# A change to a kernel

A Trainium2 kernel in raw Bass. Each change is traced through the code before it is run; then its result is given, and at the end why.

## The inputs

From the reference program:

~~~python
D_MODEL = 1024
BATCH = 1
SEQ = 256
DEPTH = 4
N_MIXERS = 3
N_A = (DEPTH + 2) // 3
N_B = (DEPTH + 1) // 3
N_C = DEPTH // 3
BLOCK = 128
N_META = 16
PAD = BLOCK - N_META
NEG = -1e30
DEEPNORM_ALPHA = (2.0 * DEPTH) ** 0.25
DEEPNORM_BETA = (8.0 * DEPTH) ** -0.25
LN_EPS = 1e-5
RMS_EPS = 1e-6
FOX_HEADS = 16
FOX_HEAD_DIM = 64
FOX_GATE_BIAS = 4.0
SWA_Q_HEADS = 16
SWA_KV_HEADS = 2
SWA_HEAD_DIM = 64
WINDOW = 128
ROPE_THETA = 500000.0
ROPE_DIM = SWA_HEAD_DIM // 4
MLA_HEADS = 16
MLA_Q_LORA = 384
MLA_KV_LORA = 256
MLA_NOPE = 64
MLA_ROPE = 32
MLA_V = 64
MLA_ROPE_THETA = 10000.0
D_FF = 2816
CONV_W = 3
kernel_name = "hybrid_fox_swa_mla_convffn_trunk"
~~~

The reference program's inputs, by name, type and shape:

~~~text
x: float32 [1, 256, 1024]
meta_tokens: float32 [16, 1024]
ln1_g: float32 [4, 1024]
ln1_b: float32 [4, 1024]
ln2_g: float32 [4, 1024]
ln2_b: float32 [4, 1024]
fox_w_in: float32 [2, 1024, 3088]
fox_b_f: float32 [2, 16]
fox_w_o: float32 [2, 1024, 1024]
swa_w_in: float32 [1, 1024, 1280]
swa_sinks: float32 [1, 16]
swa_w_o: float32 [1, 1024, 1024]
mla_w_a: float32 [1, 1024, 672]
mla_g_q: float32 [1, 384]
mla_g_kv: float32 [1, 256]
mla_w_uq: float32 [1, 384, 1536]
mla_w_ukv: float32 [1, 256, 2048]
mla_w_o: float32 [1, 1024, 1024]
ffn_w_in: float32 [4, 1024, 5632]
ffn_conv_w: float32 [4, 3, 5632]
ffn_conv_b: float32 [4, 5632]
ffn_w_out: float32 [4, 2816, 1024]
~~~

## The kernel

This version passes the check below. Parts that the changes do not touch are left out, as marked.

~~~python
from contextlib import ExitStack
import numpy as np
import concourse.bass as bass
from concourse import mybir
F32 = mybir.dt.float32
F32R = mybir.dt.float32r
ALU = mybir.AluOpType
ACT = mybir.ActivationFunctionType
P = 128
D = 1024
DC = D // P
SEQ = 256
N_META = 16
# ... lines 14 to 19 left out
HEADS = 16
HD = 64
ROPE_DIM = HD // 4
WINDOW = 128
Q_LORA, KV_LORA, MLA_ROPE = 384, 256, 32
# ... lines 25 to 32 left out
AHEAD = RING - 1
BANKS = 4
X_PARTS = 2
ROW = 320
PAIRS = HEADS // 2
CHUNKS = ((0, N_META), (N_META, N_META + P), (N_META + P, T))
SCOL = (0, 16, 160, 432)
SW = SCOL[3]
PCOL = (0, P, 3 * P)
# ... lines 42 to 45 left out
K_ROWS = {"fox": HD + 1, "swa": HD, "mla": HD + MLA_ROPE}
SCALE = {"fox": HD ** -0.5, "swa": HD ** -0.5, "mla": (HD + MLA_ROPE) ** -0.5}
class Stage:
    def __init__(self, name, panels, units, body=None, banks=BANKS):
        self.name, self.panels, self.units, self.banks = name, panels, units, banks
        self.body = body or len(panels)
        self.turns = len(panels) // self.body
        self.body_units = units // self.turns
    def new_units(self, j):
        before = {u for p in self.panels[:j] for u, _, _ in p}
# ... lines 56 to 68 stand in the diff
    return Stage(name, [[(3 * j + u, t, k) for u, t, k in one] for j in range(DC)], 3 * DC, 4)
# ... lines 70 to 76 stand in the diff
    u = p = 0
    layers = []
    for kind in KINDS:
        stages = {}
        for s in MIXER[kind] + FFN:
            stages[s.name] = (s, u, p)
            u += s.units
            p += len(s.panels)
        layers.append(stages)
    return layers, u, p
LAYERS, N_UNITS, _ = plan()
# ... lines 88 to 104 left out
CONST, N_CONST = const_columns()
INITS = 7
def build_program(nc, x, weights, consts, out):
    with ExitStack() as ctx:
        def sb(name, shape, dt=F32):
            return ctx.enter_context(nc.sbuf_tensor(name, shape, dt))
        def sem(name):
            return ctx.enter_context(nc.semaphore(name))
# ... lines 113 to 117 left out
        with nc.sbuf_tensor("keys", [P, HEADS, T], F32) as keys:
            pass
        hid2 = sb("hid2", [P, 2, FC - FA, ROW], F32R)[:, :, :, 0:T]
        queries = sb("queries", [P, HEADS, T])
        q_rope = sb("q_rope", [P, 4, T])
# ... lines 123 to 134 left out
        gated = sb("gated", [P, T])
# ... lines 136 to 139 left out
        ps = ctx.enter_context(nc.psum_tensor("ps", [P, 8, 512], F32))
# ... lines 141 to 153 left out
        panel_done, bank_free = sem("panel_done"), sem("bank_free")
# ... lines 155 to 161 left out
        taken, scored, masked, negated = sem("taken"), sem("scored"), sem("masked"), sem("negated")
# ... lines 163 to 165 left out
        v_turned, v_copied = sem("v_turned"), sem("v_copied")
        ones_row, decay_moved = sem("ones_row"), sem("decay_moved")
        gate_done, gate_act, decay_done = sem("gate_done"), sem("gate_act"), sem("decay_done")
        swapped, roped, rope_key = sem("swapped"), sem("roped"), sem("rope_key")
# ... lines 170 to 174 left out
        dve_own, act_own, pool_own = sem("dve_own"), sem("act_own"), sem("pool_own")
        class Own:
# ... lines 177 to 188 left out
            def link(self, ins):
                ins.then_inc(self.s, 1)
                self.k += 1
                value = self.i * self.per + (self.off + self.k) if self.looping else self.base + self.k
                self.eng.wait_ge(self.s, value)
        def bank(p, n=BANKS):
            return ps[:, p % n, 0:T]
# ... lines 196 to 205 left out
        def turns(eng, n, emit, first=0):
# ... lines 207 to 213 left out
        def _(sp):
# ... lines 215 to 236 left out
        def _(pe):
            def panel(s, u0, p0, i, j, rhs, ready, t0):
                pn = i * s.body + (p0 + j)
                b = bank(p0 + j, s.banks)[:, t0:T]
                if not (isinstance(pn, int) and pn < s.banks):
                    pe.wait_ge(bank_free, pn - (s.banks - 1))
                tiles = s.panels[j]
                new = set(s.new_units(j))
                for n, (u, t, k) in enumerate(tiles):
                    un = i * s.body_units + (u0 + u)
                    first = u in new
                    if first:
                        pe.wait_ge(lo_ready, un + 1)
                        new.discard(u)
                    if ready is not None and j == 0 and isinstance(i, int) and i == 0:
                        ready(k)
                    slot = (u0 + u) % RING
                    whi, wlo = w_hi[slot][:, t * P:(t + 1) * P], w_lo[slot][:, t * P:(t + 1) * P]
                    xhi, xlo = (x_part[:, t0:T] for x_part in rhs(k))
                    m = pe.matmul(b, whi, xhi, start=n == 0, stop=False)
                    if first and not (isinstance(un, int) and un == 0):
                        m.then_inc(w_used, 1)
                    pe.matmul(b, whi, xlo, start=False, stop=False)
                    m = pe.matmul(b, wlo, xhi, start=False, stop=n == len(tiles) - 1)
                m.then_inc(panel_done, 1)
            def leading_panels(s, u0, p0, rhs, ready, count, t0):
                for k in range(DC):
                    ready(k)
                    for j in range(count):
                        b, slot = bank(p0 + j)[:, t0:T], (u0 + j) % RING
                        if k == 0:
                            if p0 + j >= BANKS:
                                pe.wait_ge(bank_free, p0 + j - (BANKS - 1))
# ... lines 270 to 277 left out
                        if k == DC - 1:
                            m.then_inc(panel_done, 1)
            def gemm(layer, name, rhs, ready=None, after=None, lead=0, straight=False):
                s, u0, p0 = LAYERS[layer][name]
                t0 = LAST_FROM.get(name, 0) if layer == DEPTH - 1 else 0
                def turn(i):
                    for j in range(s.body):
                        if isinstance(i, int) and i == 0 and j < lead:
                            if j == 0:
                                leading_panels(s, u0, p0, rhs, ready, lead, t0)
                        else:
                            panel(s, u0, p0, i, j, rhs, ready, t0)
                        if after is not None:
                            after(i, j)
                if straight:
                    for i in range(s.turns):
                        turn(i)
                elif lead:
                    turn(0)
                    turns(pe, s.turns, turn, first=1)
                else:
                    turns(pe, s.turns, turn)
# ... lines 300 to 303 left out
            def from_latent(first):
                return lambda k: (hid_hi[:, LAT + first + k, :], hid_lo[:, LAT + first + k, :])
            def from_hidden(k):
                return hidden(0, k), hidden(1, k)
            def norm_ready(n):
                return lambda k: pe.wait_ge(h_ready, 8 * n + k + 1)
            n_v = [0]
            def turn_value(m, where):
                b = ps[:, where]
                for ch in (2, 0, 1):
                    a, e = ch * P, min(T, (ch + 1) * P)
                    t = pe.transpose(b[0:e - a, ch * P:(ch + 1) * P], v_t(m)[:, a:e], ident)
# ... lines 316 to 333 stand in the diff
                if hn >= 2:
                    pe.wait_ge(pt_copied, h0 + hn - 1)
                b, pr = ps[:, 4 + hn % 2], probs[:, hn % 4]
                def one(col, ch, key, keys_n=P):
                    q = CHUNKS[ch][1] - CHUNKS[ch][0]
                    c0 = PCOL[ch] + key
                    return pe.transpose(b[0:keys_n, col:col + q], pr[0:q, c0:c0 + keys_n], ident[0:q, 0:q])
                one(PT1 + TAIL - P, 1, P)
                one(PTW - P, 2, 2 * P, TAIL)
                one(0, 0, 0)
                one(N_META, 1, 0)
                one(N_META + P, 2, 0)
                one(PT1 + TAIL, 2, P).then_inc(transposed, 1)
            def mix(a, kind, m):
                pe.wait_ge(pt_copied, HEADS * a + 2 * m + 2)
                pe.wait_ge(o_split, PAIRS * a + m)
                for n, (t, lo, c0) in enumerate(((0, 0, 0), (1, P, PT1), (2, 2 * P, PT2))):
                    for s in range(2):
                        hn = 2 * m + s
                        col = (hn // 8 if kind == "swa" else hn) * HD
                        ins = pe.matmul(ps[HD * s:HD * s + HD, 6, lo:T], v_tok[:, t, col:col + HD],
                                        probs_t[:, s, c0:c0 + T - lo], start=n == 0, stop=n == 2)
                ins.then_inc(mixed, 1)
            def output(n, stage, rhs, ready=None, lead=0):
                p0 = LAYERS[n // 2][stage][2]
                def after(i, j):
                    if (i, j) == (0, lead or 1):
                        pe.wait_ge(bank_free, p0 + 1)
                        pe.matmul(ps[:, 5, 0:T], ones, h[:, 0, :], start=True, stop=True).then_inc(shift_sum, 1)
# ... lines 363 to 368 left out
                pe.wait_ge(bank_free, p0 + 8)
                pe.matmul(ps[:, 5, 0:T], ones, h[:, 7, :], start=False, stop=True).then_inc(mean_done, 1)
                pe.wait_ge(squared, 8 * n + 8)
                pe.matmul(ps[:, 6, 0:T], ones, squares[:, 1, :], start=False, stop=True).then_inc(sq_mean_done, 1)
                if n < 2 * DEPTH - 1:
                    slot = LAYERS[(n + 1) // 2][NEXT[n]][1] % RING
                    pe.wait_ge(hi_ready, LAYERS[(n + 1) // 2][NEXT[n]][1] + 1)
# ... lines 376 to 378 left out
            n_swap = [0]
            n_fox = 0
            for a, kind in enumerate(KINDS):
                nr = norm_ready(2 * a)
                if kind == "fox":
                    pv, (sq, uq, pq) = LAYERS[a]["v"][2], LAYERS[a]["qk"]
                    def value(m):
                        pe.wait_ge(bank_free, pv + m + 1)
                        if m >= 2:
                            pe.wait_ge(v_copied, n_v[0] + m - 1)
# ... lines 389 to 403 left out
                    def pair_panel(j):
                        if j % 2 == 0 and j >= 2:
                            pe.wait_ge(taken, HEADS * n_fox + j)
                        panel(sq, uq, pq, 0, j, from_h, None, 0)
                    for m in range(PAIRS + 1):
# ... lines 409 to 411 left out
                        if m:
                            pe.wait_ge(taken, HEADS * n_fox + 2 * m)
                            pe.wait_ge(bank_free, pq + 2 * m)
# ... lines 415 to 421 left out
                        if m == 2:
                            pe.wait_ge(v_copied, n_v[0])
# ... lines 424 to 430 left out
                    n_fox += 1
                elif kind == "swa":
                    perm = c("perm_swa")
                    gemm(a, "vk", from_h, nr, lead=2)
                    sq, uq, pq = LAYERS[a]["q"]
                    pv = LAYERS[a]["vk"][2]
                    def swap(src, done):
                        pe.wait_ge(bank_free, done)
# ... lines 439 to 451 stand in the diff
                            turn(a, 2 * m - 6)
                            turn(a, 2 * m - 5)
                        if 1 <= m <= PAIRS:
                            swap(queries[:, m - 1, :], pq + m)
# ... lines 456 to 461 stand in the diff
                    n_v[0] += 1
# ... lines 463 to 469 stand in the diff
                            pe.wait_ge(lat_sq, k + 1)
                            pe.matmul(ps[:, 5 if k < 3 else 6, 0:T], ones, y[:, k % 4, :],
                                      start=k in (0, 3), stop=k in (2, 4)).then_inc(lat_sum, 1)
                    def swap(src, done):
                        pe.wait_ge(bank_free, done)
                        pe.wait_ge(roped, n_swap[0])
                        pe.matmul(ps[:, 7, 0:T], perm, src, start=True, stop=True).then_inc(swapped, 1)
                        n_swap[0] += 1
# ... lines 478 to 519 stand in the diff
                    if k == 0:
                        pe.wait_ge(masked, HEADS * (a + 1))
                        pe.wait_ge(bank_free, LAYERS[a]["o"][2])
                    if k == 2:
                        turn(a, HEADS - 2)
                        turn(a, HEADS - 1)
                    if k == 5:
                        mix(a, kind, PAIRS - 1)
                    pe.wait_ge(o_split, PAIRS * a + k + 1)
# ... lines 529 to 532 left out
        def _(act):
            own = Own(act, act_own)
# ... lines 535 to 540 left out
            def units_of(layer, name, i, j):
                s, u0, _ = LAYERS[layer][name]
                for u in s.new_units(j):
                    first = u0 + u + AHEAD
# ... lines 545 to 549 left out
            def gemm(layer, name, evac=None, links=0, straight=False):
                s, _, p0 = LAYERS[layer][name]
                def turn(i):
                    own.turn(i, links)
                    for j in range(s.body):
                        for u in units_of(layer, name, i, j):
                            split_hi(u)
                        if evac is not None:
                            evac(i, j, i * s.body + (p0 + j))
                if straight:
                    for i in range(s.turns):
                        turn(i)
                else:
                    turns(act, s.turns, turn)
                own.turned(s.turns)
            n_v = [0]
            def copy_value(m, where):
                act.wait_ge(v_turned, n_v[0] + m + 1)
                b = ps[:, where]
                act.activation(v_tok[0:16, 2, m * P:(m + 1) * P], b[0:16, 2 * P:3 * P], ACT.Copy)
                act.activation(v_tok[:, 0:2, m * P:(m + 1) * P],
                               b[:, 0:2 * P].rearrange("p (c n) -> p c n", c=2), ACT.Copy).then_inc(v_copied, 1)
            def exps(a, kind, hn):
                h0, s = HEADS * a, hn % 2
                act.wait_ge(negated, h0 + hn + 1)
                if hn >= 4:
                    act.wait_ge(transposed, h0 + hn - 3)
                if kind == "swa":
                    a0, _ = CONST["sinks"]
                    act.activation(sink_exp[:, s, :], stats[:, s, 1, :], ACT.Exp, bias=cst[:, a0 + hn:a0 + hn + 1])
                for ch, (lo, hi) in enumerate(CHUNKS):
                    r = hi - lo
                    ins = act.activation(probs[0:r, hn % 4, PCOL[ch]:PCOL[ch] + hi],
                                         scores[0:r, s, SCOL[ch]:SCOL[ch + 1]], ACT.Exp,
                                         bias=stats[0:r, s, 1, ch:ch + 1],
                                         accum_out=stats[0:r, s, 2, ch:ch + 1])
                ins.then_inc(exped, 1)
            def copy_turned(a, hn):
                s = hn % 2
                act.wait_ge(transposed, HEADS * a + hn + 1)
# ... lines 590 to 597 left out
            def split_panel(a, name, j):
                for u in units_of(a, name, 0, j):
                    split_hi(u)
# ... lines 601 to 610 left out
            def output(n, stage):
                def after(i, j, pn):
# ... lines 613 to 645 left out
            for a, kind in enumerate(KINDS):
                if kind == "fox":
                    pq = LAYERS[a]["qk"][2]
# ... lines 649 to 668 left out
                    def take_q(m):
                        act.wait_ge(panel_done, pq + 2 * m + 1)
# ... lines 671 to 707 left out
                else:
                    pa = LAYERS[a]["a"][2]
                    g0 = CONST["rms_g"][0]
                    def open_latent(k):
                        act.wait_ge(panel_done, pa + k + 1)
                        if k >= 4:
                            act.wait_ge(lat_sum, k - 3)
                        act.activation(y[:, k % 4, :], bank(pa + k), ACT.Square).then_inc(lat_sq, 1)
                        act.activation(hid_hi[:, LAT + k, :], bank(pa + k), ACT.Identity,
                                       scale=cst[:, g0 + k:g0 + k + 1]).then_inc(lat_hi, 1)
                    def latent_root(n):
                        act.wait_ge(lat_sum, (3, 5)[n])
                        over = (SCALE["mla"] ** -2, 1.0)[n]
                        act.activation(squares[:, n, :], ps[:, 5 + n, 0:T], ACT.Sqrt,
                                       scale=float(D) / (Q_LORA, KV_LORA)[n] * over,
                                       bias=eps[:, (3, 1)[n]:(4, 2)[n]]).then_inc(lat_std, 1)
                    def after_a(i, j, pn):
                        if j < 5:
# ... lines 726 to 748 stand in the diff
                copy_turned(a, HEADS - 1)
                out_hi(a, PAIRS - 1)
                output(2 * a, "o")
                pu = LAYERS[a]["up"][2]
                def silu(k, slot):
                    act.wait_ge(bank_free, k * 2 + (pu + 1 - 2 * FC * a))
                    act.activation(y[:, 2 * slot, :], y[:, 2 * slot, :], ACT.Silu).then_inc(silu_done, 1)
                def hidden_hi(k, dst):
                    act.wait_ge(gate_mul, k + 1)
                    act.activation(dst, gated[:], ACT.Copy).then_inc(hid_hi_done, 1)
                def up_turn(least):
                    def turn(i):
                        for j in range(4):
# ... lines 762 to 773 left out
                            act.wait_ge(panel_done, i * 4 + (pu + j + 1))
# ... lines 775 to 784 left out
        def _(pool):
            own = Own(pool, pool_own)
            pool.memset(eps[:, 0:1], LN_EPS).then_inc(init_done, 1)
            pool.memset(eps[:, 1:2], RMS_EPS).then_inc(init_done, 1)
            pool.memset(eps[:, 3:4], RMS_EPS * SCALE["mla"] ** -2).then_inc(init_done, 1)
            for buf, value in ((stats, 1.0), (v_tok, 0.0), (probs_t, 0.0), (probs, 0.0)):
                pool.memset(buf[:], value).then_inc(init_done, 1)
            def norm(n, stage):
                _, _, p0 = LAYERS[n // 2][stage]
                for k in range(1, DC - 1):
                    pool.wait_ge(bank_free, p0 + k + 1)
# ... lines 796 to 820 left out
            for a, kind in enumerate(KINDS):
# ... lines 822 to 829 left out
                elif kind == "mla":
                    pool.wait_ge(affine_done, 8 * 2 * a)
                    pool.wait_ge(key_roped, 1)
                    for j in range(4):
                        ins = pool.tensor_copy(keys[64:96, 4 * j:4 * j + 4, :],
# ... lines 835 to 861 left out
        def _(dve):
            own = Own(dve, dve_own)
            copy = dve.tensor_copy
            def tt(out_, a_, b_, op):
                return dve.tensor_tensor(out_, a_, b_, op)
# ... lines 867 to 869 left out
            def split_units(layer, name, i, j):
                s, u0, _ = LAYERS[layer][name]
                for u in s.new_units(j):
                    first = u0 + u + AHEAD
                    if isinstance(i, int) and i * s.body_units + first >= N_UNITS:
                        continue
                    split_lo(i * s.body_units + first, first % RING)
            def gemm(layer, name, evac, links=0, before=None, straight=False):
                s, _, p0 = LAYERS[layer][name]
                def turn(i):
                    if links is not None:
                        own.turn(i, links)
                    for j in range(s.body):
                        split_units(layer, name, i, j)
                        if before is not None:
                            before(i, j)
                        dve.wait_ge(panel_done, i * s.body + (p0 + j + 1))
                        evac(i, j, bank(p0 + j), i * s.body + (p0 + j))
                if straight:
                    for i in range(s.turns):
                        turn(i)
                else:
                    turns(dve, s.turns, turn)
                if links is not None:
                    own.turned(s.turns)
            def keys_at(n):
                return at(keys, n)[0:64]
            def rope(qn, swap_no, cos, sin, dst, rows=P):
                tt(y[0:rows, 0, :], qn[0:rows], cos[0:rows], ALU.mult)
                dve.wait_ge(swapped, swap_no)
                own.link(tt(y[0:rows, 1, :], ps[0:rows, 7, 0:T], sin[0:rows], ALU.mult))
                return tt(dst, y[0:rows, 0, :], y[0:rows, 1, :], ALU.add)
            def mask_scores(a, kind, hn):
# ... lines 903 to 906 left out
                for ch, (lo, hi) in enumerate(CHUNKS):
                    r, cols = hi - lo, slice(SCOL[ch], SCOL[ch + 1])
                    ins = dve.tensor_tensor_reduce(
# ... lines 910 to 914 left out
                if kind == "swa":
                    a0, _ = CONST["sinks"]
# ... lines 917 to 921 left out
            def normalise(a, kind, hn):
# ... lines 923 to 927 left out
                for ch, (lo, hi) in enumerate(CHUNKS):
                    pr = probs[0:hi - lo, hn % 4, PCOL[ch]:PCOL[ch] + hi]
                    ins = dve.tensor_scalar(pr, pr, rinv[0:hi - lo, s, ch:ch + 1], None, ALU.mult)
# ... lines 931 to 934 left out
            def output(n, stage):
# ... lines 936 to 968 left out
                for k in range(DC):
                    if k >= CENTER_DVE:
                        dve.wait_ge(centered, (DC - CENTER_DVE) * n + k - CENTER_DVE + 1)
                    dve.scalar_tensor_tensor(h[:, k, :], h[:, k, :], ln_par[:, n, 0, k:k + 1], rstd[:],
                                             ALU.mult, ALU.mult).then_inc(rescaled, 1)
# ... lines 974 to 978 left out
            for k in range(DC):
                dve.wait_ge(norm_hi, k + 1)
                tt(h_lo[:, k, :], h[:, k, :], h_hi[:, k, :].bitcast(F32), ALU.subtract).then_inc(h_ready, 1)
            for u in range(1, AHEAD):
                split_lo(u, u)
            n_fox, n_swap, n_v = 0, 0, 0
            for a, kind in enumerate(KINDS):
                if kind == "fox":
                    pq = LAYERS[a]["qk"][2]
                    def decay():
# ... lines 989 to 1002 left out
                        dve.tensor_tensor_scan(mag, zero, lnu, 0.0, ALU.mult, ALU.add).then_inc(decay_done, 1)
                    def take_v(i, j, b, pn):
                        m = i * 4 + j
                        if m >= 4:
                            dve.wait_ge(v_turned, n_v + m - 3)
                        copy(v_t(m), b).then_inc(bank_free, 1)
# ... lines 1009 to 1014 left out
                    def take_k(m):
                        dve.wait_ge(panel_done, pq + 2 * m + 2)
                        b = bank(pq + 2 * m + 1, 2)
                        copy(keys_at(2 * m), b[0:64])
                        copy(keys_at(2 * m + 1), b[64:128]).then_inc(bank_free, 2)
                    for m in range(PAIRS + 1):
# ... lines 1021 to 1027 left out
                        if m < PAIRS:
                            split_units(a, "qk", 0, 2 * m)
                            split_units(a, "qk", 0, 2 * m + 1)
                            take_k(m)
                    n_fox += 1
                elif kind == "swa":
                    cos, sin = c("cos_swa"), c("sin_swa")
                    pq = LAYERS[a]["q"][2]
                    def vk_evac(i, j, b, pn):
                        copy(v_t(1) if j == 0 else q_rope[:, 0, :], b).then_inc(bank_free, 1)
                    gemm(a, "vk", vk_evac)
# ... lines 1039 to 1050 stand in the diff
                        rope(qn, base + m + 1, cos, sin, qn).then_inc(roped, 1)
                    for m in range(PAIRS + 2):
                        if m >= 4:
                            out_lo(a, m - 4)
# ... lines 1055 to 1070 stand in the diff
                    g0 = CONST["rms_g"][0]
                    sq, _, pq = LAYERS[a]["qkv"]
                    def latent_rstd(n):
                        dve.wait_ge(lat_std, n + 1)
                        own.link(dve.reciprocal(squares[:, n, :], squares[:, n, :]))
                    def before_a(i, j):
                        if j == 5:
                            latent_rstd(0)
                    def close_latent(i, j, b, pn):
                        if j == 5:
                            copy(gated[:], b).then_inc(bank_free, 1)
                            return
                        dve.wait_ge(lat_hi, j + 1)
                        dve.scalar_tensor_tensor(hid_lo[:, LAT + j, :], b, cst[:, g0 + j:g0 + j + 1],
                                                 hid_hi[:, LAT + j, :].bitcast(F32), ALU.mult,
                                                 ALU.subtract).then_inc(bank_free, 1)
                    q_rstd, kv_rstd = squares[:, 0, :], squares[:, 1, :]
                    gemm(a, "a", close_latent, links=None, before=before_a, straight=True)
                    def rope_key_rows():
                        own.link(tt(scores[0:32, 0, 0:T], gated[0:32, :], cos[0:32], ALU.mult))
                        dve.wait_ge(swapped, base)
                        tt(scores[0:32, 1, 0:T], ps[0:32, 7, 0:T], sin[0:32], ALU.mult).then_inc(roped, 1)
# ... lines 1093 to 1101 stand in the diff
                            r = slice(32 * t, 32 * t + 32)
                            ins = tt(queries[64:96, 4 * m + t, :], y[r, 0, :], y[r, 1, :], ALU.add)
# ... lines 1104 to 1122 stand in the diff
                            if m >= 4:
                                dve.wait_ge(v_turned, n_v + m - 3)
                            tt(v_t(m), b, kv_rstd, ALU.mult).then_inc(bank_free, 1)
                            return
                        dst, by = ((queries, q_rstd), (keys, kv_rstd))[which]
                        tt(dst[0:64, 2 * m, :], b[0:64], by[0:64], ALU.mult)
                        tt(dst[0:64, 2 * m + 1, :], b[64:128], by[64:128], ALU.mult).then_inc(bank_free, 1)
# ... lines 1130 to 1147 stand in the diff
                output(2 * a, "o")
                def conv(i, j, b, pn):
                    idx = i * 4 + j
                    par = conv_par[:, a]
                    col = (lambda w: par[:, idx, w:w + 1]) if isinstance(idx, int) else \
                        (lambda w: par[:, bass.ds(idx, 1), w])
                    yj = y[:, j, :]
                    dve.wait_ge(conv_begun, i * 4 + (2 * FC * a + j + 1))
                    own.link(dve.scalar_tensor_tensor(yj[:, 1:T], b[:, 0:T - 1], col(1), yj[:, 1:T],
                                                      ALU.mult, ALU.add))
                    dve.scalar_tensor_tensor(yj[:, 2:T], b[:, 0:T - 2], col(0), yj[:, 2:T],
                                             ALU.mult, ALU.add).then_inc(bank_free, 1)
# ... lines 1160 to 1164 left out
def units(w, per_unit=1):
    a = panels(w)
    n, _, kt, _ = a.shape
    a = a.reshape(n // per_unit, per_unit, P, kt, P).transpose(0, 2, 1, 3, 4).reshape(n // per_unit, P, -1)
    full = np.zeros((a.shape[0], P, UNIT), a.dtype)
    full[:, :, :a.shape[2]] = a
    return full
# ... lines 1172 to 1179 left out
def layer_units(a, kind, inp):
    j = a // 3
    if kind == "fox":
        w = inp["fox_w_in"][j]
        qk = np.stack([units(w[:, :D]), units(w[:, D:2 * D])], 1).reshape(2 * DC, P, UNIT)
        mixer = [units(w[:, 2 * D:3 * D]), qk, units(inp["fox_w_o"][j])]
    elif kind == "swa":
        w = inp["swa_w_in"][j]
        kd = 2 * HD
        mixer = [units(m) for m in (w[:, D + kd:], w[:, D:D + kd], w[:, :D], inp["swa_w_o"][j])]
    else:
        wa = inp["mla_w_a"][j]
        wide = np.zeros((D, 6 * P), wa.dtype)
        wide[:, :wa.shape[1]] = wa
        uq = inp["mla_w_uq"][j].reshape(Q_LORA, HEADS, HD + MLA_ROPE)
        ukv = inp["mla_w_ukv"][j].reshape(KV_LORA, HEADS, 2 * HD)
        tiles = np.concatenate([panels(uq[:, :, :HD].reshape(Q_LORA, D)), panels(ukv[:, :, :HD].reshape(KV_LORA, D)),
# ... lines 1197 to 1204 stand in the diff
def rope_tables(dim, theta, period):
    inv = (np.float32(theta) ** (-np.arange(0, dim, 2, dtype=np.float32) / np.float32(dim))).astype(np.float32)
    ang = np.arange(T, dtype=np.float32)[:, None] * inv[None, :]
    cos, sin = np.ones((P, T), np.float32), np.zeros((P, T), np.float32)
    perm = np.zeros((P, P), np.float32)
    half = dim // 2
    for p in range(P):
        d = p % period
        if d < dim:
            cos[p] = np.cos(ang[:, d % half])
# ... lines 1215 to 1221 left out
        for ch, (lo, hi) in enumerate(CHUNKS):
# ... lines 1223 to 1227 left out
def const_block(inp):
    block = np.zeros((P, N_CONST), np.float32)
    def put(name, a, rows=P):
        lo, hi = CONST[name]
# ... lines 1232 to 1234 left out
    for name, args in (("swa", (ROPE_DIM, 500000.0, HD)), ("mla", (MLA_ROPE, 10000.0, MLA_ROPE))):
        cos, sin, perm = rope_tables(*args)
# ... lines 1237 to 1252 left out
def kernel(**inputs):
    import concourse.bacc as bacc
    from concourse.bass_utils import run_bass_kernel_spmd
    inp = {k: np.asarray(v) for k, v in inputs.items()}
# ... lines 1257 to 1264 left out
    args = [nc.dram_tensor(n, a.shape, mybir.dt.from_np(a.dtype), kind="ExternalInput").ap()
# ... lines 1266 to 1270 left out
~~~

## The check

Each version is built for the chip and then run in the instruction-level simulator with its race detector on. The run must end, and the outputs must be finite and agree with the reference within bounds. A version can fail by a data race, a semaphore race, a deadlock, NaN or inf, wrong values, a read of memory that it has not written, or a refusal by the build. The simulator fills memory that was never written with NaN and refuses most reads of bytes that still belong to an earlier tile. The race detector takes semaphore waits and drains, with what follows from them, as order. Queue order serves between TensorE's matmuls and transposes, except in the row-tile case below; on another engine it does not order a compute instruction's write after an earlier compute instruction's read, whatever the distance. It also counts as data races, when nothing orders them, two engines on one PSUM bank and 32-partition quadrant, reads included; two matmuls from different row tiles of one tiling mode into one bank and quadrant; and two Pool instructions in which different Q7 cores both read or both write the same 16 partitions, the cores being counted from each operand's start partition. A wait on an engine's compute instruction covers its earlier compute instructions. Most reads of SBUF or PSUM bytes last written under another tensor's name are refused, padding included.

## Change 1, to the kernel above

~~~diff
--- before.py
+++ after.py
@@ -56,13 +56,18 @@
         return sorted({u for u, _, _ in self.panels[j]} - before)
 def whole(name, n, body=None, banks=BANKS):
     return Stage(name, [[(j, k, k) for k in range(DC)] for j in range(n)], n, body, banks)
-def parts(name, n, kt, per_unit):
-    return Stage(name, [[(j // per_unit, (j % per_unit) * kt + k, k) for k in range(kt)]
-                        for j in range(n)], n // per_unit)
 PAIR_TILES = (Q_LORA // P, KV_LORA // P, KV_LORA // P)
+ROPE_AFTER = 2
+RK = Q_LORA // P
 def latent_pairs(name):
-    one = [[(0, sum(PAIR_TILES[:w]) + k, k) for k in range(PAIR_TILES[w])] for w in range(3)]
-    return Stage(name, [[(m, t, k) for _, t, k in p] for m in range(PAIRS) for p in one], PAIRS, banks=2)
+    one = [[(sum(PAIR_TILES[:w]) + k, k) for k in range(PAIR_TILES[w])] for w in range(3)]
+    rope = [[(r * RK + k, k) for k in range(RK)] for r in range(2)]
+    groups = [rope] + [one] * ROPE_AFTER + [rope] + [one] * (PAIRS - ROPE_AFTER)
+    return Stage(name, [[(u, t, k) for t, k in p] for u, g in enumerate(groups) for p in g], PAIRS + 2, banks=2)
+def pair_panel_at(m):
+    return 3 * m + (2 if m < ROPE_AFTER else 4)
+def rope_panel_at(r):
+    return r if r < 2 else 3 * ROPE_AFTER + r
 DOWN_TILES = (8, 7, 7)
 def down(name):
     one = [(u, t, sum(DOWN_TILES[:u]) + t) for u in range(3) for t in range(DOWN_TILES[u])]
@@ -70,7 +75,7 @@
 MIXER = {
     "fox": [whole("v", 8, 4), whole("qk", 16, banks=2), whole("o", 8, 4)],
     "swa": [whole("vk", 2), whole("q", 8, banks=2), whole("o", 8, 4)],
-    "mla": [whole("a", 6), parts("r", 4, 3, 2), latent_pairs("qkv"), whole("o", 8, 4)],
+    "mla": [whole("a", 6), latent_pairs("qkv"), whole("o", 8, 4)],
 }
 FFN = [whole("up", 2 * FC, 4), down("down")]
 def plan():
@@ -316,18 +321,24 @@
                 t.then_inc(v_turned, 1)
             def score(a, kind, hn):
                 h0, s = HEADS * a, hn % 2
-                if kind == "swa":
-                    r = HD * s
-                    q, key = queries[r:r + HD, hn // 2], keys[r:r + HD, hn // 8]
-                else:
-                    q, key = queries[0:K_ROWS[kind], hn], keys[0:K_ROWS[kind], hn]
+                q, key = queries[0:K_ROWS[kind], hn], keys[0:K_ROWS[kind], hn]
                 if hn >= 2:
                     pe.wait_ge(masked, h0 + hn - 1)
                 for ch, (lo, hi) in enumerate(CHUNKS):
-                    hi_q = max(hi, P) if kind == "swa" else hi
-                    m = pe.matmul(ps[0:hi_q - lo, 2 + s, SCOL[ch]:SCOL[ch + 1]], q[:, lo:hi_q], key[:, 0:hi],
+                    m = pe.matmul(ps[0:hi - lo, 2 + s, SCOL[ch]:SCOL[ch + 1]], q[:, lo:hi], key[:, 0:hi],
                                   start=True, stop=True)
                 m.then_inc(scored, 1)
+            def score_pair(a, m):
+                if m:
+                    pe.wait_ge(masked, HEADS * a + 2 * m)
+                for ch, (lo, hi) in enumerate(CHUNKS):
+                    hi_q = max(hi, P)
+                    for s in range(2):
+                        r = HD * s
+                        ins = pe.matmul(ps[0:hi_q - lo, 2 + s, SCOL[ch]:SCOL[ch + 1]],
+                                        queries[r:r + HD, m, lo:hi_q], keys[r:r + HD, m // 4, 0:hi],
+                                        start=True, stop=True)
+                ins.then_inc(scored, 2)
             def turn(a, hn):
                 h0 = HEADS * a
                 pe.wait_ge(normed, h0 + hn + 1)
@@ -439,13 +450,11 @@
                         pe.wait_ge(roped, n_swap[0])
                         pe.matmul(ps[:, 7, 0:T], perm, src, start=True, stop=True).then_inc(swapped, 1)
                         n_swap[0] += 1
-                    swap(q_rope[:, 0, :], pv + 2)
-                    base = n_swap[0]
+                    base = n_swap[0] + 1
                     for m in range(PAIRS + 2):
                         if m >= 2:
                             pe.wait_ge(roped, base + m - 1)
-                            score(a, kind, 2 * m - 4)
-                            score(a, kind, 2 * m - 3)
+                            score_pair(a, m - 2)
                         if m == 3:
                             pe.wait_ge(v_copied, n_v[0] + 1)
                         if m >= 3:
@@ -456,6 +465,7 @@
                         if m < PAIRS:
                             panel(sq, uq, pq, 0, m, from_h, None, 0)
                         if m == 0:
+                            swap(q_rope[:, 0, :], pv + 2)
                             turn_value(1, 4)
                         if m >= 3:
                             mix(a, kind, m - 3)
@@ -463,7 +473,6 @@
                 else:
                     perm = c("perm_mla")
                     pa = LAYERS[a]["a"][2]
-                    pr = LAYERS[a]["r"][2]
                     sq, uq, pq = LAYERS[a]["qkv"]
                     def sum_squares(ks):
                         for k in ks:
@@ -478,42 +487,64 @@
                     def after_a(i, j):
                         if j == 3:
                             sum_squares(range(3))
-                    def after_r(i, j):
-                        if j == 0:
+                        if j == 5:
                             sum_squares((3, 4))
-                            swap(gated[:], pa + 6)
-                        else:
-                            swap(q_rope[:, j - 1, :], pr + j)
+                    def latent_panel(j, first):
+                        panel(sq, uq, pq, 0, j, from_latent(first), None, 0)
+                    def swap_rope(r):
+                        if r >= 2:
+                            pe.wait_ge(v_copied, n_v[0] + r - 1)
+                        swap(y[:, 2 + r % 2, :], pq + rope_panel_at(r) + 1)
+                    base = n_swap[0]
                     gemm(a, "a", from_h, nr, after=after_a, lead=3)
-                    gemm(a, "r", from_latent(0), lambda k: pe.wait_ge(bank_free, pa + k + 1), after=after_r)
-                    swap(q_rope[:, 3, :], pr + 4)
+                    pe.wait_ge(bank_free, pa + 3)
+                    latent_panel(0, 0)
+                    swap(gated[:], pa + 6)
+                    latent_panel(1, 0)
                     pe.wait_ge(bank_free, pa + 5)
                     for m in range(PAIRS + 1):
+                        p = pair_panel_at(m)
+                        if m == 0:
+                            latent_panel(p, 0)
+                            swap_rope(0)
+                        elif m < PAIRS:
+                            latent_panel(p, 0)
                         if m == 1:
-                            pe.wait_ge(roped, n_swap[0])
+                            pe.wait_ge(roped, base + 2)
                             pe.wait_ge(rope_key, 1)
+                        if m == 3:
+                            pe.wait_ge(roped, base + 3)
+                        if m == 5:
+                            pe.wait_ge(roped, base + 4)
+                        if m == 7:
+                            pe.wait_ge(roped, base + 5)
                         if m:
-                            pe.wait_ge(bank_free, pq + 3 * m - 1)
+                            pe.wait_ge(bank_free, pq + pair_panel_at(m - 1) + 2)
                             score(a, kind, 2 * m - 2)
                             score(a, kind, 2 * m - 1)
-                        if m < PAIRS:
-                            panel(sq, uq, pq, 0, 3 * m, from_latent(0), None, 0)
                         if m >= 2:
                             turn(a, 2 * m - 4)
                             turn(a, 2 * m - 3)
                         if m < PAIRS:
-                            panel(sq, uq, pq, 0, 3 * m + 1, from_latent(3), None, 0)
-                            panel(sq, uq, pq, 0, 3 * m + 2, from_latent(3), None, 0)
+                            latent_panel(p + 1, 3)
+                            latent_panel(p + 2, 3)
+                        if m == 0:
+                            swap_rope(1)
+                        if m == ROPE_AFTER - 1:
+                            latent_panel(rope_panel_at(2), 0)
+                            latent_panel(rope_panel_at(3), 0)
+                        if m == ROPE_AFTER:
+                            swap_rope(2)
+                        if m == ROPE_AFTER + 1:
+                            swap_rope(3)
+                        if m:
+                            pe.wait_ge(bank_free, pq + pair_panel_at(m - 1) + 3)
+                            pe.wait_ge(roped, n_swap[0])
+                            if m >= 2:
+                                pe.wait_ge(v_copied, n_v[0] + m - 1)
+                            turn_value(m - 1, 7)
                         if m >= 2:
-                            pe.wait_ge(v_copied, n_v[0] + m - 1)
                             mix(a, kind, m - 2)
-                        if m < PAIRS:
-                            pe.wait_ge(bank_free, pq + 3 * m + 3)
-                            if m:
-                                pe.wait_ge(v_copied, n_v[0] + m)
-                            else:
-                                pe.wait_ge(roped, n_swap[0])
-                            turn_value(m, 7)
                     n_v[0] += 8
                     pe.wait_ge(v_copied, n_v[0])
                 def o_ready(k):
@@ -726,23 +757,25 @@
                             open_latent(j)
                         if j == 4:
                             latent_root(0)
-                    def after_r(i, j, pn):
-                        if j == 0:
-                            latent_root(1)
                     gemm(a, "a", after_a)
-                    gemm(a, "r", after_r)
+                    split_panel(a, "qkv", 0)
+                    latent_root(1)
                     for m in range(PAIRS + 1):
                         if m >= 3:
                             out_hi(a, m - 3)
+                        if m < PAIRS:
+                            split_panel(a, "qkv", pair_panel_at(m))
                         if m:
                             exps(a, kind, 2 * m - 2)
-                            exps(a, kind, 2 * m - 1)
                         if m >= 2:
                             copy_turned(a, 2 * m - 4)
                             copy_turned(a, 2 * m - 3)
-                        if m < PAIRS:
-                            split_panel(a, "qkv", 3 * m)
-                            copy_value(m, 7)
+                        if m:
+                            exps(a, kind, 2 * m - 1)
+                        if m == ROPE_AFTER - 1:
+                            split_panel(a, "qkv", rope_panel_at(2))
+                        if m:
+                            copy_value(m - 1, 7)
                     n_v[0] += 8
                 out_hi(a, PAIRS - 2)
                 copy_turned(a, HEADS - 2)
@@ -1039,12 +1072,13 @@
                     dve.wait_ge(bank_free, LAYERS[a]["vk"][2] + 2)
                     n_swap += 1
                     n_v += 1
-                    own.link(rope(q_rope[:, 0, :], n_swap, cos, sin, q_rope[:, 0, :]))
-                    for g in range(2):
-                        for r in range(2):
-                            ins = copy(keys[64 * r:64 * r + 64, g, :], q_rope[64 * g:64 * g + 64, 0, :])
-                    ins.then_inc(roped, 1)
                     base = n_swap
+                    def rope_keys():
+                        own.link(rope(q_rope[:, 0, :], base, cos, sin, q_rope[:, 0, :]))
+                        for g in range(2):
+                            for r in range(2):
+                                ins = copy(keys[64 * r:64 * r + 64, g, :], q_rope[64 * g:64 * g + 64, 0, :])
+                        ins.then_inc(roped, 1)
                     def rope_q(m):
                         dve.wait_ge(roped, base + m)
                         qn = queries[:, m, :]
@@ -1055,16 +1089,19 @@
                         if m >= 2:
                             mask_scores(a, kind, 2 * m - 4)
                             mask_scores(a, kind, 2 * m - 3)
+                        if 1 <= m <= PAIRS:
+                            rope_q(m - 1)
+                        if m >= 2:
                             normalise(a, kind, 2 * m - 4)
                             normalise(a, kind, 2 * m - 3)
-                        if 1 <= m <= PAIRS:
-                            rope_q(m - 1)
                         if m < PAIRS:
                             split_units(a, "q", 0, m)
                             dve.wait_ge(panel_done, pq + m + 1)
                             dve.tensor_scalar(queries[:, m, :], bank(pq + m, 2), SCALE["swa"], None,
                                               ALU.mult).then_inc(bank_free, 1)
                             dve.wait_ge(bank_free, pq + m + 1)
+                        if m == 0:
+                            rope_keys()
                     n_swap += 8
                 else:
                     cos, sin = c("cos_mla"), c("sin_mla")
@@ -1093,9 +1130,13 @@
                         dve.wait_ge(roped, base)
                         tt(scores[0:32, 0, 0:T], scores[0:32, 0, 0:T], scores[0:32, 1, 0:T],
                            ALU.add).then_inc(key_roped, 1)
+                    def take_r(m):
+                        dve.wait_ge(panel_done, pq + rope_panel_at(m) + 1)
+                        tt(y[:, 2 + m % 2, :], bank(pq + rope_panel_at(m), 2), q_rstd, ALU.mult).then_inc(bank_free, 1)
                     def rope_r(m):
+                        dve.wait_ge(bank_free, pq + rope_panel_at(m) + 1)
                         dve.wait_ge(roped, base + m)
-                        tt(y[:, 0, :], q_rope[:, m, :], cos, ALU.mult)
+                        tt(y[:, 0, :], y[:, 2 + m % 2, :], cos, ALU.mult)
                         dve.wait_ge(swapped, base + m + 1)
                         own.link(tt(y[:, 1, :], ps[:, 7, 0:T], sin, ALU.mult))
                         for t in range(4):
@@ -1104,19 +1145,13 @@
                         ins.then_inc(roped, 1)
                     n_swap += 1
                     base = n_swap
-                    def r_evac(i, j, b, pn):
-                        tt(q_rope[:, j, :], b, q_rstd, ALU.mult).then_inc(bank_free, 1)
-                        dve.wait_ge(bank_free, pn + 1)
-                        if j == 0:
-                            rope_key_rows()
-                            latent_rstd(1)
-                        else:
-                            rope_r(j - 1)
-                    gemm(a, "r", r_evac, links=None)
-                    rope_r(3)
-                    n_swap += 4
-                    def take(j):
-                        m, which = j // 3, j % 3
+                    split_units(a, "qkv", 0, 0)
+                    take_r(0)
+                    rope_key_rows()
+                    latent_rstd(1)
+                    take_r(1)
+                    def take(m, which):
+                        j = pair_panel_at(m) + which
                         dve.wait_ge(panel_done, pq + j + 1)
                         b = bank(pq + j, 2)
                         if which == 2:
@@ -1130,18 +1165,31 @@
                     for m in range(PAIRS + 1):
                         if m >= 3:
                             out_lo(a, m - 3)
+                        if m < PAIRS:
+                            take(m, 0)
+                        if m == 0:
+                            rope_r(0)
                         if m:
                             mask_scores(a, kind, 2 * m - 2)
                             mask_scores(a, kind, 2 * m - 1)
                         if m < PAIRS:
-                            take(3 * m)
+                            take(m, 1)
+                            split_units(a, "qkv", 0, pair_panel_at(m))
+                            take(m, 2)
+                        if m == 0:
+                            rope_r(1)
+                        if m == ROPE_AFTER - 1:
+                            take_r(2)
+                            split_units(a, "qkv", 0, rope_panel_at(2))
+                            take_r(3)
                         if m:
                             normalise(a, kind, 2 * m - 2)
                             normalise(a, kind, 2 * m - 1)
-                        if m < PAIRS:
-                            split_units(a, "qkv", 0, 3 * m)
-                            take(3 * m + 1)
-                            take(3 * m + 2)
+                        if m == ROPE_AFTER:
+                            rope_r(2)
+                        if m == ROPE_AFTER + 1:
+                            rope_r(3)
+                    n_swap += 4
                     n_v += 8
                 out_lo(a, PAIRS - 2)
                 out_lo(a, PAIRS - 1)
@@ -1197,8 +1245,8 @@
                                 panels(ukv[:, :, HD:].reshape(KV_LORA, D))], 2)
         pairs = np.zeros((PAIRS, P, UNIT), wa.dtype)
         pairs[:, :, :sum(PAIR_TILES) * P] = tiles.reshape(PAIRS, P, -1)
-        mixer = [units(wide), units(uq[:, :, HD:].reshape(Q_LORA, HEADS * MLA_ROPE), 2), pairs,
-                 units(inp["mla_w_o"][j])]
+        rope = units(uq[:, :, HD:].reshape(Q_LORA, HEADS * MLA_ROPE), 2)
+        mixer = [units(wide), rope[:1], pairs[:ROPE_AFTER], rope[1:], pairs[ROPE_AFTER:], units(inp["mla_w_o"][j])]
     up = units(inp["ffn_w_in"][a])
     up = np.stack([up[:FC], up[FC:]], 1).reshape(2 * FC, P, UNIT)
     return mixer + [up, down_units(inp["ffn_w_out"][a])]
~~~

### Trace

1. Inventory, in diff order.
- `parts` goes; `latent_pairs` becomes rope, 2 pairs, rope, 6 pairs, with index helpers; `MIXER["mla"]` loses "r".
- TensorE: `score` loses its swa branch; `score_pair` is new (banks 2 and 3, `scored` += 2).
- TensorE swa: the key swap moves behind q panel 0.
- TensorE mla: "r" goes; rope panels run inside "qkv"; `swap_rope` reads `y[:, 2..3]` into bank 7; `turn_value` is one trip later.
- ACT mla: splits, `exps` and `copy_value` are reordered; `latent_root(1)` moves.
- DVE swa: `rope_keys` and `rope_q` move.
- DVE mla: `r_evac` goes; `take_r`, `take(m, which)` and the new order come in.
- Host: the rope units are interleaved with the pairs.

2. Layout. The groups hold 2+6+2+18 = 28 panels and 10 units; before it was 4+24 panels and 2+8 units, so later panel numbers keep their banks. `pair_panel_at` gives 2, 5, 10, ..., 25 and `rope_panel_at` gives 0, 1, 8, 9. The host order `rope[:1], pairs[:2], rope[1:], pairs[2:]` matches units 0, 1–2, 3, 4–9. New units appear at panels 0, 2, 5, 8, 10, ...; ACT and DVE split at just those, in that order.

3. `score_pair`. Row tiles 0–63 and 64–127 write banks 2 and 3 respectively, so two row tiles never share a bank. `keys[..., m // 4]` equals the old `hn // 8`. The wait `masked >= HEADS*a + 2*m` covers both heads of the previous pair. One increment of 2 on the last matmul stands for both heads, because matmuls complete in program order.

4. swa order. q panel 0 waits `bank_free >= pq-1 = pv+1`; its bank has the parity of pv, so the still unread vk panel pv+1 lies elsewhere. The swap then waits pv+2. `base` is the previous count + 1 on both engines. DVE trip 0 evacuates q, then runs `rope_keys` (roped = base); trip 1's `rope_q(0)` waits base and swapped base+1. TensorE trip 2 waits base+1. Does moving `rope_q(m-1)` ahead of `normalise` make a cycle? The swap of trip m follows turns of heads 2m-6 and 2m-5, normalised in DVE trip m-1, so there is no cycle. In `rope_keys` the q_rope read has `bank_free >= vk+2` before it.

5. mla counts. With 9 swaps before, TensorE `base` is 9; DVE adds 1, so its `base` is 10. The gated swap makes swapped 10, and `rope_key_rows` makes roped 10. `rope_r(0..3)` wait swapped 11..14 and give roped 11..14. Scores at m = 1, 3, 5, 7 wait roped 11, 12, 13, 14, which are heads 0–3, 4–7, 8–11, 12–15.

6. First trips. Panel 2 waits pq+1 (`take_r(0)`), panel 3 pq+2 (`take_r(1)`), panel 4 pq+3. At m=1, panels 8 and 9 wait pq+7 and pq+8, given by `take(1,1)` and `take(1,2)`, before `take_r(2)`. Panel 10 waits pq+9. The DVE evacuation order is 0..27 without a gap, so the counts stand for those panels.

7. Bank 7. `turn_value(0,7)` waits roped 12. `swap_rope(2)` waits `v_copied` n_v+1, so ACT's read of value 0 is over; `turn_value(1,7)` waits roped 13; `swap_rope(3)` waits n_v+2; value 2 waits roped 14. At m=2, TensorE waits for `rope_r(2)`, behind `normalise(3)`, behind ACT `exps(3)`; ACT has only `copy_turned(0)`, `(1)` before it, and those turns were issued earlier. The last trip, m=8, turns value 7 after pq+28 and runs `mix(6)` after n_v+8. No cycle appears.

8. `y` slots. `take_r(0)` writes y 2, which the sum of squares read; lat_sum 3, ACT and lat_std 1 order that. `take_r(1)` writes y 3 after `latent_rstd(1)`, behind lat_sum 5. `take_r(2)` rewrites y 2 after swapped 11 and `own.link` in `rope_r(0)`. `rope_r` waits its own `bank_free` count before reading. Each reuse has a wait.

9. `r_evac` removed: which waits went with it? `dve.wait_ge(bank_free, pn + 1)` stood before `rope_key_rows()`. At pn = pr it demanded pr+1, which also covered panel 5's `copy(gated[:], b).then_inc(bank_free, 1)`. Now the order is `split_units(a, "qkv", 0, 0)`, `take_r(0)`, `rope_key_rows()`, whose first instruction is `tt(scores[0:32, 0, 0:T], gated[0:32, :], cos[0:32], ALU.mult)`. Its wait on `swapped` comes only after that read.

10. Does another wait cover the copy? The copy raises bank_free to pa+6 = pq. `take_r(0)` waits panel_done pq+1. Panel 0 waits `pn - (s.banks - 1)` = pq-1 = pa+5, and before it only `bank_free >= pa+3`. The wait for pa+6 sits in `swap(gated[:], pa + 6)`, after panel 0. So panel 0 may finish while the copy is unfinished as far as semaphores say. `latent_rstd(0)` linked before the copy; `latent_rstd(1)` comes after the read.

11. The body of `split_lo` is left out. What it could wait on is weights, ACT's split or `w_used`; `w_used` for this unit comes from panel 0's first matmul, also behind only pa+5. Panel 0's `lo_ready` unit was split during stage "a", before the gated copy. No printed chain covers the copy.

12. Does the DVE queue order it? The Trainium skill's Vector page says that the flush after an operation does not make a same-engine read-after-write safe and that a semaphore is needed; it also records that one intervening operation removed the stale read on silicon. Here `take_r(0)` intervenes, so values would probably be right. The detector, however, counts waits and drains, and between compute instructions it counts queue order only on TensorE. The write of `gated` and the DVE read are therefore unordered.

13. Remaining. `mix(m-2)` has v_copied n_v+m-1; `take(m,2)` for m≥4 has v_turned n_v+m-3; keys rows 64–96 keep `rope_key`. These close.

14. Forecast. Counts, banks and order hold elsewhere. The one fault found is the lost self-wait between `copy(gated[:], b)` and the first read in `rope_key_rows`, present on every schedule. A data race on `gated` is expected; the remaining doubt is whether `split_lo`, unseen, or the detector's treatment of a distant same-engine read closes it.

Verdict before the run: it fails with a data race (chance of passing: 27 in 100).

### Result

The version failed with a data race.

~~~text
RaceCondition: Single-core race (core 0)
READ(gated) without proper synchronization with prior op WRITE(gated) which is DVE instruction #1034, but this READ is only synchronized with DVE instructions through #1033.
Prior Instruction I-13191 : DVE TensorCopy wait:S[panel_done]>=160 out=[dt.float32@gated_set:[[272, 128], [1, 272]]] in=[dt.float32@ps_set+1536:[[4096, 128], [1, 272]]]  update:S[bank_free]++1
Current Instruction I-13196 : DVE TensorTensor out=[dt.float32@scores_set:[[864, 32], [1, 272]]] in=[dt.float32@gated_set:[[272, 32], [1, 272]], dt.float32@cst_set+1920:[[3575, 32], [1, 272]]] op=AluOpType.mult  update:S[dve_own]++1
~~~

## Trying a fix

Step 9 found it: I-13191 is `copy(gated[:], b)`, DVE #1034, and I-13196 the first read in `rope_key_rows`, ordered only through #1033. A repair can restore the removed self-wait; after `take_r(0)` the count is pq+1, covering the copy too.

~~~diff
--- before.py
+++ after.py
@@ -1148,4 +1148,5 @@
                     split_units(a, "qkv", 0, 0)
                     take_r(0)
+                    dve.wait_ge(bank_free, pq + 1)
                     rope_key_rows()
                     latent_rstd(1)
~~~

The count pq+1 is reached by `take_r(0)`, which stands just before the wait, so no deadlock arises; a wait on that DVE instruction covers the earlier copy of `gated`. The next increment, from `take_r(1)`, follows the wait. The self-waits printed in `rope_r` close the reads of `y`. The remaining risk is a second fault in the reordered attention trips, which the first report may have hidden. Chance of passing: 76 in 100.

The patched version passed the check.

The run confirms that the wait for pq+1 orders the read in `rope_key_rows` after the copy; it was not run on a chip. The patch cures the fault. Its count includes `take_r(0)` itself, as the deleted wait's did, so that operation and the first multiply no longer overlap as far as semaphores go; a wait for pq placed before `take_r(0)` would cover the copy alone, but it was not run. The change's new order stays.

## Why change 1 failed

The rule comes from the check and the message: order on DVE needs a wait or a drain, not queue position. Before the change, the self-wait in `r_evac` protected these lines. Harm on a chip is unclear (not run): the Trainium skill's Vector page calls a back-to-back read-after-write unsafe, but one intervening operation removed the stale read when measured, and `take_r(0)` is one.

The trace in hindsight. The forecast was right. Steps 9 and 10 decided it: the deleted wait, and panel 0 reaching one count less than the copy's.

Two details of step 7 are false. "`mix(6)` after n_v+8" should be n_v+7: at m = 8 the wait is n_v+m-1, and the n_v+8 wait follows the loop; step 13 has it right. "ACT has only `copy_turned(0)`, `(1)` before it" omits `split_panel` of panel 10 and `exps(2)` in the same trip. Neither touches the finding.

Step 11 rested on left-out lines: the body of `split_lo`, and RING for where the unit was split. The result settles both doubts of step 14: no unseen wait covers the copy, and the detector objects even with an operation between. The patched version's pass shows no second fault behind the first.

To carry over. When a change deletes or moves a wait, list the semaphore count it reached, and check that every later access that relied on it still has a wait or a drain that covers the earlier access. Between compute instructions, queue order serves in its place only on TensorE, and there not between two matmuls from different row tiles of one tiling mode into one bank and quadrant; a wait through another engine may reach too low a count.
